# A change to a kernel

A Trainium2 kernel in Tile. Each change is traced through the code before it is run; then its result is given, and at the end why.

## The inputs

From the reference program:

~~~python
D_MODEL = 1024
BATCH = 1
SEQ = 512
DEPTH = 1
CHUNK = 64
Q_BLOCK = 128
N_MEM = 256
EPS = 1e-6
GLA_HEADS = 4
GLA_DK = D_MODEL // 16
GLA_DV = D_MODEL // 8
GLA_LOWRANK = 16
GLA_TAU = 16.0
FOX_HEADS = 8
FOX_DH = D_MODEL // 16
MEM_HEADS = 4
MEM_DH = D_MODEL // 8
D_FF = 4 * D_MODEL
N_BRANCH = 3
GLA_K = GLA_HEADS * GLA_DK
GLA_V = GLA_HEADS * GLA_DV
FOX_W = FOX_HEADS * FOX_DH
MEM_W = MEM_HEADS * MEM_DH
PROJ_SIZES = (GLA_K, GLA_K, GLA_V, GLA_V, GLA_LOWRANK, FOX_W, FOX_W, FOX_W, FOX_HEADS, MEM_W, N_BRANCH * D_MODEL)
D_IN = 2 * GLA_K + 2 * GLA_V + GLA_LOWRANK + 3 * FOX_W + FOX_HEADS + MEM_W + N_BRANCH * D_MODEL
kernel_name = "hybrid_gla_fox_memory_gated_block"
_drawn_inputs = setup_inputs
def setup_inputs(seed: int = 0) -> dict:
    key = jax.random.key(seed)
    ks = jax.random.split(key, 20)
    f32 = jnp.float32
    def nrm(k, shape, fan_in):
        return jax.random.normal(k, shape, f32) * (fan_in ** -0.5)
    def gain(k, shape):
        return 1.0 + 0.02 * jax.random.normal(k, shape, f32)
    L = DEPTH
    return {
        "x": jax.random.normal(ks[0], (BATCH, SEQ, D_MODEL), f32),
        "mem": jax.random.normal(ks[1], (BATCH, N_MEM, D_MODEL), f32),
        "g_mix": gain(ks[2], (L, D_MODEL)),
        "w_in": nrm(ks[3], (L, D_MODEL, D_IN), D_MODEL),
        "w_alpha_up": nrm(ks[4], (L, GLA_LOWRANK, GLA_K), GLA_LOWRANK),
        "b_alpha": 0.02 * jax.random.normal(ks[5], (L, GLA_K), f32),
        "b_forget": jax.random.uniform(ks[6], (L, FOX_HEADS), f32, 1.0, 5.0),
        "g_gla_head": gain(ks[7], (L, GLA_HEADS, GLA_DV)),
        "g_mem": gain(ks[8], (L, D_MODEL)),
        "w_mem_kv": nrm(ks[9], (L, D_MODEL, 2 * MEM_W), D_MODEL),
        "w_gla_o": nrm(ks[10], (L, GLA_V, D_MODEL), GLA_V),
        "w_fox_o": nrm(ks[11], (L, FOX_W, D_MODEL), FOX_W),
        "w_mem_o": nrm(ks[12], (L, MEM_W, D_MODEL), MEM_W),
        "w_out": nrm(ks[13], (L, D_MODEL, D_MODEL), D_MODEL),
        "g_ffn": gain(ks[14], (L, D_MODEL)),
        "w_ff1": nrm(ks[15], (L, D_MODEL, D_FF), D_MODEL),
        "w_ff2": nrm(ks[16], (L, D_FF, D_MODEL), D_FF),
        "g_final": gain(ks[17], (D_MODEL,)),
    }
def setup_inputs(seed=0):
    import zlib
    import numpy as np
    out = dict(_drawn_inputs(seed))
    spreads = {}
    factors = {'g_mix': 3.76,
     'b_alpha': 8.0,
     'g_gla_head': 23.076,
     'g_mem': 8.0,
     'g_ffn': 11.998,
     'g_final': 8.231}
    for name, (base, spread) in spreads.items():
        noise = np.random.default_rng([zlib.crc32(name.encode()), seed]).standard_normal(out[name].shape)
        drawn = base * np.exp(spread * noise) if base else spread * noise
        out[name] = __import__('jax').numpy.asarray(drawn.astype(out[name].dtype))
    for name, factor in factors.items():
        out[name] = (out[name] * factor).astype(out[name].dtype)
    return out
~~~

## The kernel

This version passes the check below. Parts that the changes do not touch are left out, as marked.

~~~python
from contextlib import ExitStack, contextmanager
from functools import partial
from itertools import chain, islice
import concourse.bass as bass
import concourse.tile as tile
from concourse import mybir
from concourse._compat import with_exitstack
F32 = mybir.dt.float32
F32R = mybir.dt.float32r
U8 = mybir.dt.uint8
BF16 = mybir.dt.bfloat16
AF = mybir.ActivationFunctionType
ALU = mybir.AluOpType
AX = mybir.AxisListType
P = 128
D = 1024
S = 512
M = 256
KT = D // P
NT = S // P
# ... lines 21 to 49 left out
def hybrid_block(ctx, tc, chunks, wst, memT, xT, xN, gffn, gfin, wup, cst, out):
    nc = tc.nc
    PSUM = bass.MemoryType.PSUM
    index = {c: i for i, c in enumerate(chunks)}
    uid = [0]
    def nm(s):
        uid[0] += 1
        return f"{s}_{uid[0]}"
    cp = ctx.enter_context(tc.tile_pool(name="const", bufs=1))
    wp = ctx.enter_context(tc.tile_pool(name="weights", bufs=3))
    pmm = ctx.enter_context(tc.tile_pool(name="pmm", bufs=4, space=PSUM))
    pa = ctx.enter_context(tc.tile_pool(name="pa", bufs=4, space=PSUM))
    dram = ctx.enter_context(tc.tile_pool(name="dram", bufs=1, space=bass.MemoryType.DRAM))
    def pool(name, side=None, bufs=1):
        return tc.tile_pool(name=name, bufs=bufs, side=side, reuse_waits="tile")
    def mmt(shape=None):
        return pmm.tile(shape or [P, 512], F32, tag="mm", name=nm("mm"))
    def at_(shape=None):
        return pa.tile(shape or [P, 512], F32, tag="a", name=nm("a"))
    def f(ap):
        return ap.bitcast(F32)
    cst_s = cp.tile([P, 6 * P], F32, name="cst_s")
    ones = cp.tile([P, P], F32, name="ones")
    mhalf = cp.tile([P, 8], F32, name="mhalf")
    cols_s = cp.tile([P, 24], F32, name="cols_s")
    msk_s = cp.tile([P, 2, P], U8, name="msk_s")
    wup_s = cp.tile([P, 264], F32R, name="wup_s")
    ident, tri, mids = (cst_s[:, i * P:(i + 1) * P] for i in range(3))
    cmask = cst_s[:, 5 * P:]
    gmix, ghead = cols_s[:, 0:8], cols_s[:, 16:20]
    def small(pool_, n, tag, name=None, bufs=1):
        return pool_.tile([P, LINE], F32, tag=tag, name=name or nm(tag), bufs=bufs)[:, :n]
    tsum = {(n, q): dram.tile([2 if 0 < q < 4 else 1, P, 1024], F32, name=f"T{n}_{q}") for q in range(5) for n in (1, 2, 3, 4)}
    def sum_ops():
        for n, src, add in ((1, "11", 0), (3, "12", 0), (1, "12", 1), (3, "22", 1), (2, 1, 0), (2, "22", 1), (4, 2, 0), (4, "21", 1)):
            for q in (0, 4, 1, 2, 3):
                i = index["F", q % 4, 0 if q else 1, src] if isinstance(src, str) else None
                yield tsum[n, q], tsum[src, q] if i is None else wst[i:i + (2 if 0 < q < 4 else 1)], add
    sums = [islice(sum_ops(), *x) for x in ((35,), (35, None))]
    late_on, merged, chunk_n, cast_now, low_now, hold = [], [None], [0], [None], [None], [None]
    def next_sum(after):
# ... lines 91 to 97 stand in the diff
                else:
                    d = nc.gpsimd.dma_start(to, src)
            tc.add_manual_dep(d.ins, after.name, mybir.DependencyInfo(mybir.DependencyClass.Sync, mybir.DependencyReason.DATA),
                              reason="pace")
    @contextmanager
    def in_order(*others):
        engines = (mybir.EngineType.DVE, mybir.EngineType.Activation, mybir.EngineType.SP, *others)
        traced = nc.cur_bb.bb.instructions
        last, behind = traced[-1], {}
        yield
        for i in traced[next(k for k in reversed(range(len(traced))) if traced[k] is last) + 1:]:
            if i.engine in engines:
                if i.engine in behind:
                    tc.add_manual_dep(i, behind[i.engine].name, mybir.DependencyInfo(
                        mybir.DependencyClass.NoSync, mybir.DependencyReason.DATA), reason="order")
                behind[i.engine] = i
    def load_w(key, eng=None):
        i = index[key]
        raw = wp.tile([P, 1024], F32, tag="raw", name=nm("raw"))
        (eng or nc.sync).dma_start(raw, wst[i])
        return raw
    def split_w(raw):
        hi = wp.tile([P, 1024], F32R, tag="hi", name=nm("whi"))
        lo = wp.tile([P, 1024], F32R, tag="lo", name=nm("wlo"))
        with tc.issue_after(hold[0]) if hold[0] is not None else ExitStack():
            cast = nc.scalar.copy(hi, raw)
        low_now[0] = nc.vector.tensor_tensor(lo, raw, f(hi), op=ALU.subtract).ins
        cast_now[0] = cast.ins
        next_sum(cast.ins)
        return hi, lo
    def get_w(key):
        return split_w(load_w(key))
    def mm3(ps, lh, ll, rh, rl, start, stop, on=False):
        nc.tensor.matmul(ps, lh, rh, start=start, stop=False, skip_group_check=on)
        nc.tensor.matmul(ps, lh, rl, start=False, stop=False, skip_group_check=on)
        nc.tensor.matmul(ps, ll, rh, start=False, stop=stop, skip_group_check=on)
    def gT(key, rhi, rlo, evac, n=S):
        hi, lo = (t.rearrange("p (k c) -> p k c", k=KT) for t in (get_w(key) if isinstance(key[0], str) else key))
        ps = mmt()
        for k in range(KT):
            mm3(ps[:, :n], hi[:, k, :], lo[:, k, :], rhi[:, k, :], rlo[:, k, :], k == 0, k == KT - 1)
            if k == KT - 1:
                evac(ps)
            yield
    def gN(keys, lhs, nt, mk, evac, tail=1, get=None):
# ... lines 143 to 145 left out
        for js in steps:
            ws = {j: [t.rearrange("p (k c) -> p k c", k=2) for t in (get or get_w)(keys[j])] for j in js}
            for t in range(nt):
                for j in js:
                    for kk in range(2):
                        k = 2 * j + kk
                        a, b = lhs(k, slice(t * P, (t + 1) * P))
                        mm3(pss[t], a, b, ws[j][0][:, kk, :], ws[j][1][:, kk, :], k == 0, k == 2 * n - 1)
                        if k == 2 * n - 1:
                            evac(t, pss[t])
# ... lines 156 to 160 left out
    def weave(steps, units, *gens, shares=None):
# ... lines 162 to 164 left out
        for i, st in enumerate(steps):
            st()
            due = units * sum(shares[:i + 1]) // sum(shares)
            while done < due and next(fill, fill) is not fill:
# ... lines 169 to 172 left out
    def split(hi, lo, src):
        nc.scalar.copy(hi, src)
        return nc.vector.tensor_tensor(lo, src, f(hi), op=ALU.subtract).ins
# ... lines 176 to 192 left out
    uhl = up.tile([P, 2, KT, S], F32R, tag="uhl", name="uhl")
# ... lines 194 to 198 left out
    gkT = [gp.tile([P, S], F32, name=f"gkT{j}") for j in range(2)]
    gqT = [gp.tile([P, S], F32, name=f"gqT{j}") for j in range(2)]
    gv = gp.tile([P, NT, 512], F32, name="gv")
    sg = [gp.tile([P, S], F32, name=f"sg{j}") for j in range(4)]
    ofh = [ofp.tile([P, S], F32R, name=f"ofh{j}") for j in range(4)]
    ofl = [ofp.tile([P, S], F32R, name=f"ofl{j}") for j in range(4)]
# ... lines 205 to 208 left out
    with pool("front") as fp:
# ... lines 210 to 213 left out
        xt = fp.tile([P, KT, S], F32, name="xt")
        pre = {}
        def lead(key, loads=1, parts=1, after=(None, None, None)):
# ... lines 217 to 219 left out
            for i in range(loads):
                sl = slice(i * 1024 // loads, (i + 1) * 1024 // loads)
                with behind(after[0]):
                    d = nc.sync.dma_start(raw[:, sl], wst[index[key]][:, sl]).ins
            for i in range(parts):
                sl = slice(i * 1024 // parts, (i + 1) * 1024 // parts)
                with behind(after[1]):
                    a = nc.scalar.copy(hi[:, sl], raw[:, sl]).ins
                with behind(after[2]):
                    v = nc.vector.tensor_tensor(lo[:, sl], raw[:, sl], f(hi[:, sl]), op=ALU.subtract).ins
                after = yield d, a, v
        def behind(ins):
            return tc.issue_after(ins) if ins is not None else ExitStack()
# ... lines 233 to 241 left out
        def mem_load(eng, j, end=0, after=None):
            n = 2 * M
            at = j and j * P * n + P * 24
            with behind(after):
                return eng.dma_start(mem_s[:, (3 - j) * n:(4 - j) * n + end],
                                     memT[at:at + P * (n + end)].rearrange("(p c) -> p c", p=P)).ins
        mem_load(nc.scalar, 0, 24)
        d = mem_load(nc.scalar, 1)
        with tc.issue_after(d):
            act = nc.scalar.activation(warm, warm, AF.Exp).ins
        vec, load = None, None
        for j in range(4):
            parts = None
            if j > 1:
                load = mem_load(nc.sync, j, after=load)
            for k in (2 * j, 2 * j + 1):
                with behind(act):
                    act = nc.scalar.mul(mxh[:, k, :], memr[:, KT - 1 - k, :], gmem[:, k:k + 1]).ins
                with behind(vec):
                    vec = nc.vector.scalar_tensor_tensor(mxl[:, k, :], memr[:, KT - 1 - k, :], gmem[:, k:k + 1], f(mxh[:, k, :]),
                                                         op0=ALU.mult, op1=ALU.subtract).ins
                if parts is None:
                    parts = lead(chunks[j], 1 if j else 2, 2, (load, act, vec))
                    load, act, vec = next(parts)
                else:
                    _, act, vec = parts.send((None, act, vec))
# ... lines 268 to 272 left out
        next(lead(chunks[4], after=(load, act, vec)))
# ... lines 274 to 276 left out
        def x_square(j):
            sq = fp.tile([P, 2, S], F32, tag="xsq", name=nm("xsq"), bufs=3)
# ... lines 279 to 282 left out
            sqs.append(sq)
# ... lines 284 to 351 left out
        run(islice(mv, 8))
        low = lead_w(chunks[7], vraws[1])
# ... lines 354 to 357 left out
        power = nc.gpsimd.tensor_tensor(rx, ms, mhalf[:, :NT], op=ALU.pow).ins
        tc.add_manual_dep(low().ins, power.name, mybir.DependencyInfo(mybir.DependencyClass.Sync, mybir.DependencyReason.DATA),
                          reason="rest")
        k_copies(range(4))
        run(islice(mv, 2))
# ... lines 363 to 389 left out
        run(islice(mv, 4))
# ... lines 391 to 419 left out
    with pool("fox") as xp:
        gaT = xp.tile([P, S], F32R, tag="oT", name="gaT")
        def ga_evac(ps):
            hold[0] = nc.scalar.activation(gaT, ps, AF.Identity, bias=cols_s[:, 20:21]).ins
            nc.vector.tensor_tensor(gaT[64:96], ps[64:96], f(gaT[64:96]), op=ALU.subtract)
        def proj(c, evac):
            return gT(("T", "w_in", c), uhi, ulo, evac)
# ... lines 427 to 436 left out
        def decay_logs():
# ... lines 438 to 444 left out
            e = nc.scalar.activation(ab, ab, AF.Exp, scale=-1.0).ins
            with tc.issue_after(e):
                for t in range(NT):
                    e = nc.scalar.activation(sg[t][:, :256], sg[t][:, :256], AF.Exp, scale=-1.0).ins
            with tc.issue_after(e):
                e = nc.scalar.activation(ab, ab, AF.Ln, bias=1.0).ins
# ... lines 451 to 481 left out
        def fox_pair(j):
            QK[j] = [xp.tile([P, S], F32R, tag=g, name=nm(g), bufs=2) for g in ("Qh", "Ql", "Kh", "Kl")]
            qh, ql, kh, kl = QK[j]
            def q_evac(ps):
                nc.scalar.mul(qh, ps, 0.125)
                pend.append(lambda: nc.vector.scalar_tensor_tensor(ql, ps, 0.125, f(qh), op0=ALU.mult, op1=ALU.subtract))
            def k_evac(ps):
                nc.scalar.copy(kh, ps)
                pend.append(lambda: nc.vector.tensor_tensor(kl, ps, f(kh), op=ALU.subtract))
# ... lines 491 to 493 left out
        def first_pair():
            evacs = fox_pair(0)
            ws = [[x.rearrange("p (k c) -> p k c", k=KT) for x in pre[chunks[n]]] for n in (8, 9)]
            pss = [mmt() for _ in range(2)]
            for k in range(KT):
                for u in (uhi, ulo):
                    if k == 0:
                        run(islice(mv, 1))
                    for w, ps in zip(ws, pss):
# ... lines 503 to 509 left out
            for w, ps, evac in zip(ws, pss, evacs):
                for k in range(KT):
                    nc.tensor.matmul(ps, w[1][:, k, :], uhi[:, k, :], start=False, stop=k == KT - 1)
                evac(ps)
        pend = []
        def low_parts(after=None):
            with tc.issue_after(after) if after is not None else ExitStack():
                for op in pend:
                    op()
            pend.clear()
        live, rows = {}, {}
# ... lines 521 to 579 left out
        def fox_values(h):
# ... lines 581 to 589 left out
            th = xp.tile([P, S], F32, tag="th", name=nm("th"))
            nc.scalar.copy(th[a], po[b])
            if e == 0:
                live["o"] = xp.tile([P, S], F32, tag="oT", name=nm("oT"))
            oT = live["o"]
            nc.vector.tensor_tensor(oT[a], po[a], th[a], op=ALU.add)
# ... lines 596 to 603 left out
        def v_chunks(c, evac):
            return gN([("N", "w_in", 2 * j, c) for j in range(4)], of(uhi, ulo), NT, mmt, evac)
# ... lines 606 to 609 left out
        run(islice(fv, 16))
        decay_sums()
        run(islice(fv, 4))
# ... lines 613 to 615 left out
        run(islice(fv, 5))
# ... lines 617 to 633 left out
        steps.append((V_, 7, 0))
# ... lines 635 to 639 left out
    mp = mst.enter_context(pool("merge", side="right"))
    acc = [mp.tile([P, D], F32, name=f"acc{t}") for t in range(NT)]
    ogp = mst.enter_context(pool("ogla", side="right"))
    xsp = mst.enter_context(pool("sums", side="right"))
    omst = ExitStack()
    omp = omst.enter_context(pool("omem", side="right"))
    omt = [omp.tile([P, 2, S], F32R, tag=f"om{j}", name=f"om{j}") for j in range(4)]
# ... lines 647 to 649 left out
    def outputs(wo, oh, ol, to):
        for c in range(2):
            ws = [[x.rearrange("p (k c) -> p k c", k=2) for x in get_w(("N", wo, 2 * j, 512 * c))] for j in range(2)]
            for t in range(NT):
                ps = mmt()
                sl = slice(t * P, t * P + P)
                for k in range(4):
                    mm3(ps, oh[k][:, sl], ol[k][:, sl], ws[k // 2][0][:, k % 2, :], ws[k // 2][1][:, k % 2, :], k == 0, k == 3)
                    if k == 3:
                        nc.scalar.copy(half_of(to[t], c), ps)
                    yield
    def gla_g(j, pool_, tag):
        def evac(ps):
            tt = pool_.tile([P, S], F32, tag=tag, name=nm("tt"))
            nc.scalar.activation(tt, ps, AF.Tanh, scale=0.5)
            nc.vector.scalar_tensor_tensor(sg[j], tt, 1.0, ps, op0=ALU.add, op1=ALU.mult)
            nc.vector.tensor_scalar(sg[j], sg[j], ghead[:, j:j + 1], 0.5, op0=ALU.mult, op1=ALU.mult)
        return proj(OFF["gg"] + P * j, evac)
# ... lines 668 to 678 left out
    with pool("mematt") as ap:
        sc = float(P) ** -0.5
        st = {}
        def mem_q(h):
            def evac(ps):
                st["q", h] = [ap.tile([P, S], F32R, tag=g, name=nm(g), bufs=2) for g in ("qh", "ql")]
                split(*st["q", h], ps)
            return proj(OFF["mq"] + P * h, evac)
# ... lines 687 to 709 left out
        def mem_turn(h):
            Pm = st["p", h]
            ph, pl = st["t", h] = [ap.tile([P, 2, S], F32R, tag=g, name=nm(g), bufs=1) for g in ("ph", "pl")]
# ... lines 713 to 728 left out
        weave([partial(fn, i) for fn, i, _ in steps], 48, gla_g(0, mp, "th"), gla_g(1, mp, "th"),
# ... lines 730 to 734 left out
    ogt = [ogp.tile([P, 2, S], F32R, tag=f"og{j}", name=f"og{j}") for j in range(4)]
# ... lines 736 to 740 left out
    with pool("gla") as lp:
# ... lines 742 to 744 left out
        def decays(j):
# ... lines 746 to 759 left out
            kn = lp.tile([P, S], F32, tag="kn", name=nm("kn"))
            kp = lp.tile([P, S], F32, tag="kp", name=nm("kp"))
            kn_ins = nc.vector.tensor_tensor(kn, gkT[j], en, op=ALU.mult).ins
            with tc.issue_after(kn_ins):
                qp, qn = (lp.tile([P, S], F32, tag=g, name=nm(g), bufs=2) for g in ("qpos", "qneg"))
# ... lines 765 to 827 left out
        def gla_turn(h):
# ... lines 829 to 832 left out
            og = lp.tile([P, S], F32, tag="og", name=nm("og"))
# ... lines 834 to 836 left out
        def gate_ready(n):
            ready.append(get_w(gate_key("gate_fox", 1, n)))
        def u_left(n, x):
            to = [omp.tile([P, 1024], F32R, tag=f"om{j}", name=nm("s")) for j in ((0, 1) if n == 1 else (2, 3))]
            lefts[n] = [t.rearrange("p (k t) -> p k t", k=4) for t in to]
# ... lines 842 to 848 left out
            (decays, (0,), 13), (key_turn, (0,), 5), (gla_scores, (0,), 2), (decays, (1,), 9), (key_turn, (1,), 4),
            (gla_values, (0,), 3), (gla_scores, (1,), 5), (gla_turn, (0,), 0), (gla_turn, (1,), 4), (gla_values, (1,), 10),
            (u_lefts, (), 0), (gate_ready, (0,), 0), (gla_turn, (2,), 6), (gate_ready, (1,), 0), (gla_turn, (3,), 0))
        weave([partial(fn, *a) for fn, a, _ in steps], 64, gla_k(1), gla_q(1),
              outputs("w_mem_o", omh, oml, ymem), gla_g(2, lp, "og"), gla_g(3, lp, "og"), shares=[n for *_, n in steps])
    gst.close()
    hp = ctx.enter_context(pool("h"))
    def h_tile(t, name):
        return hp.tile([P, D], F32, tag=f"h{t}", name=nm(name))
    hss = small(hp, 2 * NT, "hss").rearrange("p (t c) -> p t c", c=2)
    def sumsq(sq, src, t, c, n):
        nc.scalar.activation(sq, src[:, 512 * c:512 * c + 512], AF.Square, accum_out=hss[:, t, n:n + 1])
        if n == 0:
            nc.vector.tensor_scalar(hss[:, t, 0:1], hss[:, t, 0:1], 1.0 / D, EPS, op0=ALU.mult, op1=ALU.add)
    def rms_tile(pool_, t):
        ms = pool_.tile([P, 1], F32, tag="ms", name=nm("ms"), bufs=2)
        r = pool_.tile([P, 1], F32, tag="rr", name=nm("rr"), bufs=2)
        nc.vector.tensor_scalar(ms, hss[:, t, 1:2], 1.0 / D, hss[:, t, 0:1], op0=ALU.mult, op1=ALU.add)
        nc.gpsimd.tensor_tensor(r, ms, mhalf[:, :1], op=ALU.pow)
        return r
    late = ExitStack()
    with pool("outp") as op_:
        def own_tile(i, g):
            return op_.tile([P, 1024], F32R, tag=f"f{i}{g}", name=nm(f"f{i}{g}"))
        quad = lambda t: t.rearrange("p (k t) -> p k t", k=4)
        S1, S4 = (lefts[n] for n in (1, 4))
        S2 = [quad(own_tile(1, g)) for g in "hl"]
        S3 = [t[:, 0:4, 256:512] for t in (uhi, ulo)]
        GATE = {1: [t[:, 0:4, 0:256] for t in (uhi, ulo)], 2: [t[:, 4:8, 0:256] for t in (uhi, ulo)],
                4: [t[:, 4:8, 256:512] for t in (uhi, ulo)], 5: S1, 6: S2, 3: S4, 7: S3}
        def left(to, raw):
            nc.scalar.copy(to[0], raw)
            nc.vector.tensor_tensor(to[1], raw, f(to[0]), op=ALU.subtract)
        def vec(to, x, y, op=ALU.add):
            return nc.vector.tensor_tensor(to, x, y, op=op).ins
        GATES = ("gate_fox", "gate_mem", "gate_gla")
        ORDER = (1, 2, 5, 3, 6, 7, 4)
        rounds = [(g, n) for g in range(3) for n in ORDER]
        rounds[-1:] = [("Y", 1), (2, 4), ("Y", 0), ("O", 1), ("O", 0)]
# ... lines 888 to 894 stand in the diff
            g, n = r
            raws[r, c] = load_w({"Y": ("N", "w_gla_o", 2 * c, 512 * n), "O": ("N", "w_out", 4 * n + 2 * c, 0)}[g] if g in ("Y", "O")
                                else gate_key(GATES[g], n, c))
        def load_sum(g, n, other):
            nc.sync.dma_start(sum_tile(g, n, other), wst[index[gate_key(GATES[g], "12" if other else "11", n)]])
        def plus(g, n, other, b):
            nc.gpsimd.dma_start(sum_tile(g, n, other), wst[index[gate_key(GATES[g], b, n)]], accum_op=ALU.add)
        def source(r, c):
            return raws[r, c] if (r, c) in raws else sum_tile(r[0], c, r[1] == 7)
        def pair_tiles():
            split_n[0] += 1
            if split_n[0] % 4:
                return [wp.tile([P, 1024], F32R, tag=x, name=nm(x)) for x in ("hi", "lo")]
            return [own_tile(0, x) for x in "hl"]
        def high(r, c):
            ws[r, c] = pair_tiles()
            next_sum(nc.scalar.copy(ws[r, c][0], source(r, c)).ins)
        def low(r, c):
            hi, lo = ws[r, c]
            nc.vector.tensor_tensor(lo, source(r, c), f(hi), op=ALU.subtract)
            if r[0] not in ("Y", "O") and r[1] in (1, 5, 6) and r != (0, 1):
                plus(r[0], c, 0, {1: "12", 5: "22", 6: "21"}[r[1]])
        def mms(r, t):
            g, n = r
            if g in ("Y", "O"):
                lh, ll = (ogh, ogl) if g == "Y" else ([x[:, 4 * n + k] for k in range(4)] for x in (mh, ml))
                if t == 0 and r != ("O", 0):
                    wide[g, n] = [(at_ if g == "O" or n else mmt)() for _ in range(NT)]
                ps = wide[g, n or int(g == "O")][t]
                start, stop = r != ("O", 0), r != ("O", 1)
            else:
                lh, ll = ([x[:, k] for k in range(4)] for x in GATE[n])
                if t == 0 and n in (1, 2, 5):
                    cur[n] = [(at_ if n == 2 else mmt)() for _ in range(2)]
                ps = cur[{1: 1, 6: 1, 7: 1, 4: 1, 2: 2, 5: 5, 3: 5}[n]][t]
                start, stop = n in (1, 2, 5), True
            for c in range(2):
                wh, wl = (x.rearrange("p (k c) -> p k c", k=2) for x in ws[r, c])
                for k in range(2):
                    kk = 2 * c + k
# ... lines 935 to 947 stand in the diff
                last_merge(n, t)
            if g == "O" and n == 0:
                res_evac(0)(t, wide["O", 1][t])
            if n == 1 and g in (0, 1, 2):
                if t == 0:
                    th[g, 0, 0] = buffer(0)
                nc.scalar.copy(th[g, 0, 0][:, t], cur[1][t])
            if n == 2:
                vec(th[g, 0, 0][:, t], th[g, 0, 0][:, t], cur[2][t])
                tanh(g, 0, 0, t)
            if n == 5:
                if t == 0:
                    th[g, 1, 1] = buffer(1)
                nc.scalar.copy(th[g, 1, 1][:, t], cur[5][t])
            if n == 6:
                if t == 0:
                    th[g, 0, 1] = buffer(2)
                x = th[g, 0, 1][:, t]
                nc.scalar.copy(x, cur[1][t])
                vec(x, cur[5][t], x, ALU.subtract)
                tanh(g, 0, 1, t)
            if n == 7:
                x = th[g, 1, 1][:, t]
                vec(x, x, cur[1][t], ALU.subtract)
# ... lines 972 to 978 stand in the diff
        def merge(g, i, c, half):
            t = 2 * i + half
            x, a = th[g, i, c][:, half], half_of(acc[t], c)
            if g == 0:
# ... lines 983 to 989 stand in the diff
            vec(a, a, x)
        def turn(t, c):
            pt = (at_ if c else mmt)([P, 4, P])
            for k in range(4):
                nc.tensor.transpose(pt[:, k, :], half_of(acc[t], c)[:, k * P:(k + 1) * P], ident)
            h, l = (x[:, 4 * c:4 * c + 4, spans[t]] for x in (mh, ml))
            nc.scalar.mul(h, pt, 0.5)
            nc.vector.scalar_tensor_tensor(l, pt, 0.5, f(h), op0=ALU.mult, op1=ALU.subtract)
        def sum_three():
            x = xsum[2]
            nc.vector.scalar_tensor_tensor(x, x, -1.0, A22[0], op0=ALU.mult, op1=ALU.subtract)
            vec(x, x, A22[1], ALU.subtract)
        def res_evac(c):
            def go(t, ps):
                cs = slice(512 * c, 512 * c + 512)
                added[t] = nc.vector.tensor_tensor(hN[t][:, cs], hN[t][:, cs], ps, op=ALU.add).ins
                sumsq(unp[0].tile([P, 512], F32, tag="hsq", name=nm("hsq"), bufs=2), hN[t], t, c, c)
                if c == 1:
                    r = rms_tile(unp[0], t)
                    un[t] = unp[0].tile([P, D], F32, tag="un", name=nm("un"), bufs=2)
                    for g in range(2):
                        gs_ = slice(512 * g, 512 * g + 512)
                        scaled[t] = nc.vector.scalar_tensor_tensor(un[t][:, gs_], hN[t][:, gs_], r, gf[:, gs_],
                                                                   op0=ALU.mult, op1=ALU.mult).ins
            return go
        unp, un, added, scaled = [], {}, {}, {}
        at_round = {r: i for i, r in enumerate(rounds)}
        loads, early, after = {}, {}, {}
        def at(when, key, fn, *args, shift=0):
            when.setdefault(max(0, at_round[key] + shift), []).append((fn, args))
        for g in range(3):
            for c in range(2):
                at(loads, (g, 1), get, (g, 2), c, shift=-3)
            for c in range(2):
                at(loads, (g, 1), get, (g, 3), c, shift=c)
                at(loads, (g, 5), plus, g, c, 1, "22")
                if g < 2:
                    at(loads, (g, 7), load_sum, g + 1, c, 0)
                    at(loads, (g, 4), load_sum, g + 1, c, 1)
        for r, back in ((("Y", 1), -4), (("Y", 0), -2), (("O", 1), -2), (("O", 0), -2)):
            for c in range(2):
                at(loads, r, get, r, c, shift=back)
        for r, fn, *args in (((0, 5), left, S2, xsum[2]), ((0, 5), sum_three),
                             ((0, 6), left, S3, xsum[2])):
            at(early if r[1] == 6 else after, r, fn, *args)
        def go(when, i):
            for fn, args in when.get(i, []):
                fn(*args)
        ws.update({((0, 1), n): w for n, w in enumerate(ready)})
        split_n[0] = 2
        mh = ml = None
        hN, now = [], [rounds[0]]
        with in_order(mybir.EngineType.Pool):
            for other in range(2):
                for n in range(2):
                    load_sum(0, n, other)
            for n in range(2):
                plus(0, n, 0, "12")
            for i, r in enumerate(rounds):
                now[0] = r
                if r == (2, 7):
                    omst.close()
                    mhp = late.enter_context(pool("mhl"))
                    mh, ml = (mhp.tile([P, KT, S], F32R, name=x) for x in ("mh", "ml"))
                if r == ("Y", 0):
                    hN += [h_tile(t, "h") for t in range(NT)]
                    gf = hp.tile([P, D], F32, tag="gf", name="gf")
                    for t in (2, 3, 0, 1):
                        nc.sync.dma_start(hN[t], xN[t * P:(t + 1) * P, :])
                    nc.sync.dma_start(gf, gffn)
                if r == ("O", 0):
                    mst.close()
                    unp.append(late.enter_context(pool("un")))
# ... lines 1063 to 1088 stand in the diff
        b11, b12 = ([bp.tile([P, 1024], F32, name=f"b{n}{i}") for i in range(2)] for n in ("11", "12"))
        plain = {(0, 0): b11[0], (0, 1): b11[1], (1, 0): b12[0], (1, 1): b12[1]}
        own_n = [0]
        def own_w(key):
            hi, lo = (own_tile(own_n[0] % 4, g) for g in "hl")
            own_n[0] += 1
            split(hi, lo, load_w(key))
            return hi, lo
        def out_w(key):
            return own_w(key) if key[2] < 4 else get_w(key)
        c1 = gN([("N", "w_out", 2 * j, 512) for j in range(4)], of(mh, ml), NT, mmt, res_evac(1), tail=4, get=out_w)
        run(islice(c1, 24))
        with tc.issue_after(cast_now[0]), tc.issue_after(low_now[0]):
            ws = [own_w(("F", 0, 0, b)) for b in ("11", "21")]
        def u2_turn(t):
            for g in range(2):
                pt = at_([P, 4, P])
                for k in range(4):
                    nc.tensor.transpose(pt[:, k, :], un[t][:, (4 * g + k) * P:(4 * g + k + 1) * P], ident)
                sl = slice(t % 2 * P, t % 2 * P + P)
                if g or t < 2:
                    last = split(*(x[:, 2 * g + t // 2, :, sl] for x in u2), pt)
                copy = nc.scalar.copy(plain[t // 2, g].rearrange("p (k t) -> p k t", k=4)[:, :, sl], pt).ins
            return last, copy
        U2 = {1: (u2, 0), 2: (u2, 2), 3: (u2, 1), 4: (u2, 3)}
        def first_mms(n, w, ps, go=None, low_last=False):
            wh, wl = (t.rearrange("p (a k c) -> p a k c", a=2, k=4) for t in w)
            (uh, ul), s = U2[n]
            def mm(a, k, x, y, start, stop):
                nc.tensor.matmul(ps[:, a, :], x[:, a, k, :], y[:, s, k, :], start=start, stop=stop, skip_group_check=go is not None)
            for low in range(1 + low_last):
                for a in range(2):
                    for k in range(4):
                        if not low:
                            mm(a, k, wh, uh, k == 0 if go is None else go and a == k == 0, False)
                            mm(a, k, wh, ul, False, False)
                        if low or not low_last:
                            mm(a, k, wl, uh, False, k == 3 and (go is None or a == 1))
                        yield
        banks = [[mmt([P, 2, 256]) for _ in range(2)] for _ in range(2)]
        u2_turn(0)
        run(islice(c1, 5))
# ... lines 1131 to 1133 left out
        run(first_mms(1, ws[0], banks[0][0], True))
        rest = first_mms(2, ws[1], banks[0][1], True)
        run(islice(rest, 4))
# ... lines 1137 to 1140 left out
    with pool("ff") as yp:
# ... lines 1142 to 1148 left out
        held = {}
        def scratch():
            return yp.tile([P, S], F32, tag="sq", name=nm("sq"), bufs=2)
        def sub(to, x, y, op=ALU.subtract):
            return nc.vector.tensor_tensor(to, x, y, op=op).ins
        def add(to, x, op=ALU.add):
            return nc.vector.tensor_tensor(to, to, x, op=op).ins
        split_now = [None, None]
        def split_b(raw):
            hi, lo = (wp.tile([P, 1024], F32R, tag=g, name=nm(g)) for g in ("hi", "lo"))
            split_now[0] = nc.scalar.copy(hi, raw).ins
            split_now[1] = nc.vector.tensor_tensor(lo, raw, f(hi), op=ALU.subtract).ins
            return hi, lo
        load_n = [0]
        def fetch(src):
            load_n[0] += 1
            raw = (yp if load_n[0] % 4 == 0 else wp).tile([P, 1024], F32, tag="raw", name=nm("raw"))
            nc.sync.dma_start(raw, src)
            return raw
        def ring(src):
            return split_b(fetch(src))
# ... lines 1170 to 1172 left out
        def left(i, slot, src):
            split(ch[i][:, slot, :], cl[i][:, slot, :], src)
# ... lines 1175 to 1187 left out
        def first_quarter():
# ... lines 1189 to 1192 left out
            raws, ws = {}, {}
            def get(n, i):
                raws[n, i] = fetch(block(0, n, i))
            def high(n, i):
                hi, lo = (wp.tile([P, 1024], F32R, tag=g, name=nm(g)) for g in ("hi", "lo"))
                ws[n, i] = hi, lo
                nc.scalar.copy(hi, raws[n, i])
            def low(n, i):
                hi, lo = ws[n, i]
                return nc.vector.tensor_tensor(lo, raws[n, i], f(hi), op=ALU.subtract).ins
            def mms(n, i):
                run(first_mms(n, ws[n, i], banks[i][n in (2, 5, 3)], n in (1, 2, 5), True))
            def part(x, src, lows=False):
                x = [z.rearrange("p k t -> p (k t)") for z in x]
                if not lows:
                    nc.scalar.copy(x[0], src)
                else:
                    nc.vector.tensor_tensor(x[1], src, f(x[0]), op=ALU.subtract)
            sums = [[x[:, n] for x in u2s] for n in range(3)]
            fours = [[x[:, 1, 2 * k:2 * k + 2, :] for x in u2] for k in range(2)]
            def left_high(i, slot, src):
                nc.scalar.copy(ch[i][:, slot, :], src)
            def left_low(i, slot, src):
                nc.vector.tensor_tensor(cl[i][:, slot, :], src, f(ch[i][:, slot, :]), op=ALU.subtract)
            for n, behind in ((1, added[3]), (2, scaled[3])):
                get(n, 1)
                high(n, 1)
# ... lines 1220 to 1225 left out
            with tc.issue_after(norm_end[0]), tc.issue_after(norm_end[1]), in_order():
                nc.scalar.copy(o11[0], flat[0][1])
                sub(b_22, b_21, b_22)
                high(5, 0)
                add(o11[0], flat[0][0])
                part(sums[0], b_22)
                low(5, 0)
                get(6, 0)
                part(sums[0], b_22, True)
# ... lines 1235 to 1238 left out
                high(5, 1)
                nc.scalar.copy(o11[1], flat[1][1])
                left_high(0, 0, o11[0])
                part(sums[1], b_11)
# ... lines 1243 to 1245 left out
                part(sums[1], b_11, True)
                high(6, 0)
# ... lines 1248 to 1251 left out
                high(6, 1)
# ... lines 1253 to 1262 left out
                high(3, 0)
# ... lines 1264 to 1272 left out
                part(sums[2], b_21)
                part(sums[2], b_21, True)
                high(3, 1)
# ... lines 1276 to 1278 left out
                high(7, 0)
# ... lines 1280 to 1290 left out
                high(7, 1)
# ... lines 1292 to 1296 left out
                high(4, 0)
# ... lines 1298 to 1302 left out
                high(4, 1)
# ... lines 1304 to 1310 left out
                def second(n, i, ps):
                    w = [x.rearrange("p (k c) -> p k c", k=2) for x in ws[n, 2 + i]]
# ... lines 1313 to 1318 left out
                for i in range(2):
                    raws[1, 2 + i] = raws[5, 2 + i] = b11[i]
                high(1, 2)
                low(1, 2)
                square(0)
                high(1, 3)
# ... lines 1325 to 1330 left out
                high(2, 2)
# ... lines 1332 to 1336 left out
                high(2, 3)
# ... lines 1338 to 1345 left out
                high(5, 2)
# ... lines 1347 to 1350 left out
                high(5, 3)
# ... lines 1352 to 1359 left out
            def rest():
                for t in range(2):
                    evac(0, 2, t, two[t])
# ... lines 1363 to 1390 left out
        def joint_product(n, w, to):
            wh, wl = (t.rearrange("p (a k c) -> p a k c", a=2, k=4) for t in w)
            u = u2j[:, :, 0] if n == 1 else u2sj[:, :, 0]
            for a in range(2):
# ... lines 1395 to 1398 left out
                x = to[:, 256 * a:256 * a + 256]
# ... lines 1400 to 1412 left out
        def evac(q, n, t, ps):
            if n in (1, 2):
                add(C(0, 0, t), ps)
            if n == 3:
                add(C(0, 1, t), ps)
            if n == 6:
                add(C(0, 1, t), ps, ALU.subtract)
                if q == 0:
                    nc.scalar.copy(R7[t], ps)
                else:
                    add(R7[t], ps)
            if n == 7:
                add(R7[t], ps)
            if n == 4:
                add(C(1, 0, t), ps)
        CHAIN = (3, 6, 7, 4)
        LEFT = {1: 0, 2: 1, 5: 2, 3: 0, 6: 3, 7: 1, 4: 2}
        def load_blocks(q):
            for b, to in (("11", b11), ("12", b12)):
                for i in range(2):
                    last = nc.sync.dma_start(to[i], wst[index["B", q, i, b]]).ins
            return last
        def factor_raw(q, n, i):
            if n in (2, 3):
                return fetch(wst[index["B", q, i, {2: "21", 3: "22"}[n]]])
            to, x = {1: (b11, None), 5: (b11, "12"), 6: (b11, "22"), 7: (b12, "22"), 4: (b11, "21")}[n]
            if x is not None:
                nc.gpsimd.dma_start(to[i], wst[index["B", q, i, x]], accum_op=ALU.add)
            return to[i]
        def second_mms(q, n, js, ps, w, ts=range(2), cols=slice(0, 512), fresh=None):
            keep, on = n in (1, 5), q == NQ - 1 and n in CHAIN
            first, end = fresh or (not (keep and q or on), not keep or q == NQ - 1)
            for t in ts:
# ... lines 1446 to 1450 left out
                if q < NQ - 1 and js[-1] == 1 and not keep and (q or n != 2):
                    evac(q, n, t, ps[t])
# ... lines 1453 to 1470 left out
        def last_product():
            q = NQ - 1
            ws, raws, two = {}, {}, [mmt() for _ in range(2)]
            one, five = held[1], held[5]
            def get(n, i):
                raws[n, i] = factor_raw(q, n, i)
            def high(n, i):
                ws[n, i] = [wp.tile([P, 1024], F32R, tag=g, name=nm(g)) for g in ("hi", "lo")]
                nc.scalar.copy(ws[n, i][0], raws[n, i])
            def low(n, i):
                hi, lo = ws[n, i]
                nc.vector.tensor_tensor(lo, raws[n, i], f(hi), op=ALU.subtract)
            def mms(n, *js, to=None, **kw):
                w = {i: [x.rearrange("p (k c) -> p k c", k=2) for x in ws[n, i]] for i in js}
                second_mms(q, n, js, to or {2: two, 5: five, 3: five}.get(n, one), w, **kw)
            def left_high(i, slot, src):
                nc.scalar.copy(ch[i][:, slot, :], src)
            def left_low(i, slot, src):
                nc.vector.tensor_tensor(cl[i][:, slot, :], src, f(ch[i][:, slot, :]), op=ALU.subtract)
# ... lines 1490 to 1516 left out
            with in_order():
                for i in range(2):
                    high(1, i)
# ... lines 1520 to 1523 left out
                high(2, 0)
# ... lines 1525 to 1530 left out
                high(2, 1)
# ... lines 1532 to 1537 left out
                high(5, 0)
# ... lines 1539 to 1542 left out
                high(5, 1)
# ... lines 1544 to 1551 left out
                high(3, 0)
# ... lines 1553 to 1556 left out
                high(3, 1)
# ... lines 1558 to 1564 left out
                high(6, 0)
# ... lines 1566 to 1570 left out
                high(6, 1)
# ... lines 1572 to 1577 left out
                high(7, 0)
# ... lines 1579 to 1584 left out
                high(7, 1)
# ... lines 1586 to 1591 left out
                high(4, 0)
# ... lines 1593 to 1601 left out
                high(4, 1)
# ... lines 1603 to 1619 left out
                mms(4, 0, 1, ts=[1], to=[None, one[1][:, :256]], cols=slice(0, 256))
# ... lines 1621 to 1626 left out
                mms(4, 0, 1, ts=[1], to=[None, rest], cols=slice(256, 512), fresh=(True, True))
# ... lines 1628 to 1701 left out
    same = (s // 64) == (t // 64)
# ... lines 1703 to 1717 left out
def build(chunks, arrays):
# ... lines 1719 to 1722 left out
    out = nc.dram_tensor("out_0_dram", (S, D), F32, kind="ExternalOutput").ap()
# ... lines 1724 to 1727 left out
def kernel(**inputs):
# ... lines 1729 to 1732 left out
    return r.results[0]["out_0_dram"].reshape(1, S, D)
~~~

## The check

Each version is built for the chip and then run in the instruction-level simulator with its race detector on. The run must end, and the outputs must be finite and agree with the reference within bounds. A version can fail by a data race, a semaphore race, a deadlock, NaN or inf, wrong values, a read of memory that it has not written, or a refusal by the build. The simulator fills memory that was never written with NaN and refuses most reads of bytes that still belong to an earlier tile. Tile gives a tile its slot at its first write; tiles of one tag take their slots in the order in which the code first writes them, while other ready work may be reordered; a deadlock over slots is found when the kernel is built.

## Change 1, to the kernel above

~~~diff
--- before.py
+++ after.py
@@ -91,7 +91,7 @@
         chunk_n[0] += 1
         if chunk_n[0] <= 7:
             return
-        for to, src, add_ in islice(sums[len(late_on)], 1 if late_on or chunk_n[0] <= 14 else 2):
+        for to, src, add_ in islice(sums[len(late_on)], 2 if chunk_n[0] <= 16 else 1):
             with tc.issue_after(merged[0]) if late_on else ExitStack():
                 if add_:
                     d = nc.gpsimd.dma_start(to, src, accum_op=ALU.add, max_dma_last_dim=8192)
@@ -888,7 +888,7 @@
         pair = [[h_tile(2 * m + n, "wb") for n in range(2)] for m in range(2)]
         def sum_tile(g, n, other):
             return pair[(g + other) % 2][n]
-        raws, ws, cur, th, wide, todo = {}, {}, {}, {}, {}, []
+        raws, ws, cur, th, wide, todo, bent = {}, {}, {}, {}, {}, [], []
         spans = [slice(t * P, t * P + P) for t in range(NT)]
         split_n = [0]
         def get(r, c):
@@ -935,13 +935,17 @@
                     mm3(ps, lh[kk][:, spans[t]], ll[kk][:, spans[t]], wh[:, k, :], wl[:, k, :], start and kk == 0, stop and kk == 3,
                         g not in ("Y", "O"))
         def buffer(m):
-            return op_.tile([P, 2, S], F32, tag=f"ct{m}" if m < 2 else "f3h", name=nm("ct"))
+            return op_.tile([P, 2, S], F32, tag=("ct0", "ct1", "f3h", "f2h")[m], name=nm("ct"))
         def tanh(g, i, c, t):
             x = th[g, i, c]
             if t:
+                bent.append((x, (g, i, c)))
+        def bend():
+            for x, to in bent:
                 nc.scalar.activation(x, x, AF.Tanh, scale=0.5)
-                if g < 2:
-                    todo.extend((g, i, c, t) for t in range(2))
+                if to[0] < 2:
+                    todo.extend((*to, t) for t in range(2))
+            bent.clear()
         def evac(r, t):
             g, n = r
             if g == "Y":
@@ -972,7 +976,7 @@
                 tanh(g, 1, 1, t)
             if n == 4:
                 if t == 0:
-                    th[g, 1, 0] = buffer(2)
+                    th[g, 1, 0] = buffer(3)
                 nc.scalar.activation(th[g, 1, 0][:, t], cur[1][t], AF.Tanh, scale=0.5)
                 if g < 2:
                     todo.append((g, 1, 0, t))
@@ -983,7 +987,7 @@
                 nc.vector.scalar_tensor_tensor(a, x, 1.0, a, op0=ALU.add, op1=ALU.mult)
             else:
                 nc.vector.scalar_tensor_tensor(x, x, 1.0, half_of(ymem[t], c), op0=ALU.add, op1=ALU.mult)
-                merged[0] = nc.gpsimd.tensor_tensor(a, a, x, op=ALU.add).ins
+                merged[0] = vec(a, a, x)
         def last_merge(c, t):
             x, a = th[2, t // 2, c][:, t % 2], half_of(acc[t], c)
             nc.vector.scalar_tensor_tensor(x, x, 1.0, wide["Y", c][t], op0=ALU.add, op1=ALU.mult)
@@ -1063,26 +1067,29 @@
                 go(loads, i)
                 go(early, i)
                 n = NT if r[0] in ("Y", "O") else 2
-                parts, due = todo[:2], [(r2, c) for r2 in rounds[i + 1:i + 2] for c in range(2)]
-                del todo[:2]
+                parts, due = todo[:1], [(r2, c) for r2 in rounds[i + 1:i + 2] for c in range(2)]
+                del todo[:1]
+                for x in parts:
+                    merge(*x)
+                if i:
+                    evac(rounds[i - 1], NT - 1 if rounds[i - 1][0] in ("Y", "O") else 1)
                 for t in range(n):
                     mms(r, t)
-                    if t:
+                    if t == 0:
+                        for x in due:
+                            high(*x)
+                            low(*x)
+                        bend()
+                        go(after, i)
+                        if r == (2, 7):
+                            late_on.append(1)
+                    else:
                         evac(r, t - 1)
                     if r == ("Y", 0):
                         turn(t, 1)
                     if r == ("O", 1):
                         turn(t, 0)
-                    if t == 0:
-                        for x in parts:
-                            merge(*x)
-                        for x in due:
-                            high(*x)
-                            low(*x)
-                        go(after, i)
-                        if r == (2, 7):
-                            late_on.append(1)
-                evac(r, n - 1)
+            evac(r, n - 1)
         u2j = up.tile([P, 2, 4, 4, 256], F32R, tag="uhl", name="u2")
         u2 = [u2j[:, i] for i in range(2)]
         bp = ctx.enter_context(pool("blocks", side="right"))
~~~

### Trace

1. The hunks in diff order.
   - `next_sum`: two DRAM sum steps per call while `chunk_n[0] <= 16`, otherwise one, whatever `late_on` holds.
   - New list `bent`.
   - `buffer(m)`: tags ct0, ct1, f3h, f2h.
   - `tanh` only records the tile. `bend()` runs the activation and fills `todo`.
   - `th[g, 1, 0]` moves from `buffer(2)` to `buffer(3)`.
   - The second merge step goes from Pool to DVE.
   - Round loop: one merge per round, at its head. The last evac of round i-1 moves into round i before its matmuls. `bend()` runs after `mms(r, 0)`. A final evac follows the loop.

2. Sum steps. `sums[0]` has 35 items. Calls 8 to 16 take 9*2 = 18, and the remaining 17 end at call 33. Before, 7*2 = 14 left 21, ending at call 35. `sums[1]` holds the last 5 of 40. `late_on` is set in round 19 after that round's highs. The highs for rounds 21 to 24 come later and give 8 calls, more than 5. The DRAM tiles belong to Tile, which orders load, accumulate and read. This closes.

3. `issue_after(merged[0])` now names a DVE instruction while the body issues a Pool DMA. The helper adds edges only for instructions on that engine, so it adds none. The Sync dependency on `after.name` still paces the DMA, and data dependencies are separate. Only an ordering preference is lost.

4. Operands of `vec(a, a, x)`: `acc` and `th` are F32 SBUF tiles of equal width, and DVE may take both. DVE runs the preceding write of x, and Tile still inserts the wait that the Trainium skill ("VectorE: DVE Perf Modes") requires for a same-engine read after write. Legal.

5. Round numbers. g=0 has rounds 0..6 for n = 1,2,5,3,6,7,4; g=1 has 7..13; g=2 has 14..19 without n=4. Then (Y,1)=20, (2,4)=21, (Y,0)=22, (O,1)=23, (O,0)=24.

6. Queue of merges, with (g,i,c) and half. In g=0, n=2 finishes its evac in round 2, so 000 joins after that round's pop. It is popped in 3 and 4. Round 5 pops nothing, because 001 joins in 5. Round 6 pops 001,0 and round 7 pops 001,1. 011 joins in 6; 010,0 joins in 6 and 010,1 in 7. Rounds 8, 9 pop 011; rounds 10, 11 pop 010. For g=1, 100 joins in 9 and is popped in 12, 13. 101 joins in 12 and is popped in 14, 15. 111 joins in 13 and is popped in 16, 17. 110 joins in 13 and 14 and is popped in 18, 19. g=2 adds none. All 16 merges are done by round 19.

7. Are slots reused before old merges? ct0: new first writes in rounds 7 and 14, old merges end in 4 and 13. f3h: new in 11 and 18, old merges end in 7 and 15. f2h: new in 13 and 21, old end in 11 and 19. ct1: new in 9, old ends at the head of 9. The next ct1 is first written in round 16 by `nc.scalar.copy(th[g, 1, 1][:, t], cur[5][t])`, while merge 111,1 is written in round 17. This is a real inversion in code order.

8. Does that inversion close a cycle? The copy on Activation waits for release of the old ct1 tile, hence for merge 111,1 on DVE. That merge stands at the head of round 17, before `evac(16, 1)`. Its DVE predecessors are round 16's merge 111,0, the evac of (15,1), and two `low` calls. The n=5 evac has no DVE work. The `low` calls need the `high` copies, which stand before the blocked copy on Activation. The merge's own inputs are x, bent in round 13, and earlier acc and ymem values. `in_order` chains each engine only with itself, with no edge from DVE to the waiting copy. PE work of round 17 into cur[5] waits on the copy, but no merge input comes from it. So DVE can run the merge, release the slot, and let Activation go on. No cycle.

9. The old tile cannot be overwritten early either: the release depends on all accessors, and `merge` finds x under key (1,1,1), distinct from (2,1,1). Values stay right.

10. PSUM at the shifted evacs. Round 4 (n=6): evac half 0 after `mms(r, 1)`, half 1 at the head of round 5 before `mms` of n=7 adds to cur[1]. The n=1, 7 and 4 cases match. `cur` is replaced only in `mms` at t == 0, after the previous evac. For n=6, cur[5] already includes n=3, and the next cur[5] comes in the next g. Each partial sum is read before the following product enters. Each DVE subtraction has one PSUM input.

11. Tail. Round 20 begins with evac of (2,7) half 1, then `mms`, then `bend()`, which applies tanh to 211. `last_merge(1, 0)` comes after at t=1. `last_merge(1, 3)` is at the head of round 21, and `turn(t, 1)` reads acc in 22. Half 1 of (2,4) is evacuated at the head of 22, before `last_merge(0, t)`. `last_merge(0, 3)` is at the head of 23, before `turn(0, 0)`. Round 24 evacuates (O,1) half 3, for which no printed evac branch applies. The trailing evac gives `res_evac(0)` its t=3.

12. Banks in the tail. (Y,1) takes four `a` slots, released by the evacs ending at the head of 21. Round 22's (Y,0) takes four `mm` slots after cur[1] and cur[5] have been read. Its turns use `a`. (O,1) takes four `a` slots once those turns are read, and its turns use `mm` after `last_merge(0, 3)`. Each release precedes its claim in code order.

13. Tag f2h: is it new space? `own_tile(own_n[0] % 4, g)` already uses f2h in this pool at 4096 bytes, and [P, 2, 512] F32 is also 4096 bytes. No growth. Its later writers follow `last_merge(0, t)`.

14. Pools closing. `omst.close()` runs at the head of round 19, and now merge 110,1 in round 19 follows it, reading `ymem`. Before, merging ended in round 14. The printed lines show acc in `mp`, closed only at round 24; the allocation of `ymem` is left out. If it sat in `omp`, the read would follow the close. No printed line says so, so this stays open.

15. Weighing. The riskiest printed access is the ct1 claim in round 16 ahead of merge 111,1. It closes because that merge is the first DVE work of round 17 and the release counts every accessor. The unseen home of `ymem` keeps some doubt. The forecast is that the version builds, runs and agrees.

Verdict before the run: it passes the check (chance of passing: 72 in 100).

### Result

The version passed the check. It also gave the right result on a Trainium2 chip.

## Why change 1 passed

A near version deadlocked:

~~~text
DeadlockException: Deadlock detected!
Tile raw_571_3607 (needed by I-3608, InstDMACopy from kernel.py::117) is waiting for a slot of tag 'raw' of pool 'weights' (bufs=3); all of that tag's slots are held by raw_547_3444, raw_548_3446, raw_563_3566.
Tile ct_562_3564 (needed by I-3565, InstActivation from kernel.py::980) is waiting for a slot of tag 'f3h' of pool 'outp' (bufs=1); all of that tag's slots are held by ct_553_3481.
If the tiles on a line above must be live at the same time, raise bufs= for their tag or give some of them another tag.
  line 1738, in kernel: nc = build(chunks, arrays)
  line 1731, in build: with tile.TileContext(nc, schedule_with_timeline_sim=True) as tc:
~~~

From that version to this one:

~~~diff
--- before.py
+++ after.py
@@ -936,5 +936,5 @@
                         g not in ("Y", "O"))
         def buffer(m):
-            return op_.tile([P, 2, S], F32, tag=f"ct{m}" if m < 2 else "f3h", name=nm("ct"))
+            return op_.tile([P, 2, S], F32, tag=("ct0", "ct1", "f3h", "f2h")[m], name=nm("ct"))
         def tanh(g, i, c, t):
             x = th[g, i, c]
@@ -977,5 +977,5 @@
             if n == 4:
                 if t == 0:
-                    th[g, 1, 0] = buffer(2)
+                    th[g, 1, 0] = buffer(3)
                 nc.scalar.activation(th[g, 1, 0][:, t], cur[1][t], AF.Tanh, scale=0.5)
                 if g < 2:
@@ -1070,11 +1070,11 @@
                 parts, due = todo[:1], [(r2, c) for r2 in rounds[i + 1:i + 2] for c in range(2)]
                 del todo[:1]
+                for x in parts:
+                    merge(*x)
+                if i:
+                    evac(rounds[i - 1], NT - 1 if rounds[i - 1][0] in ("Y", "O") else 1)
                 for t in range(n):
                     mms(r, t)
                     if t == 0:
-                        for x in parts:
-                            merge(*x)
-                        if i:
-                            evac(rounds[i - 1], NT - 1 if rounds[i - 1][0] in ("Y", "O") else 1)
                         for x in due:
                             high(*x)
~~~

The likeliest break is a slot claimed on Activation before its old tile's last merge on DVE, because `in_order` chains each engine. In the near version, n=6 and n=4 both used `f3h`, matching the message: `ct_562_3564`, needed by an InstActivation, waits on `ct_553_3481`.

The message does not name the round; g=1 is likely. There n=4 first writes in round 13, but the merges of `th[1, 0, 1]` are in rounds 14 and 15. Round 14's `low` calls stand before the second merge and need `high` copies queued behind the blocked activation. That closes the cycle; the `raw` line fits those stuck copies.

`buffer(3)` gives n=4 `f2h`, whose old merges end in rounds 11 and 19, before writes in 13 and 21. `f3h` is then claimed in 11 and 18, after merges in 7 and 15. The inverted `ct1` claim (16 against 17) holds because that merge is round 17's first DVE work.

Moving `evac(rounds[i - 1], ...)` ahead of `mms` also matters: otherwise `mms` of n=1 rebinds `cur[1]` before the n=4 half 1 evac reads it. That fault was hidden by the deadlock; not run.

The rule comes from code and message: a slot's claim must not precede, through engine order, the release it awaits.

The trace in hindsight. Steps 6 to 8 decided it: the merge queue was run by hand (16 pops, in rounds 3, 4 and 6 to 19), each claim was set against its old tile's last merge, and the one inversion, `ct1`, was followed through both engine queues. Recounted, these hold. Step 10 also closed the `cur` rebinding with "after the previous evac".

Step 2 is false about the version before the change. The removed line `1 if late_on or chunk_n[0] <= 14 else 2` takes one item in each of calls 8 to 14, so 7 items, and then two per call for the other 28, ending at call 28 and not at 35. The change therefore ends `sums[0]` five calls later, not two earlier. The count for the new version, ending at call 33, is right, and the verdict did not rest on the comparison. Step 14 rested on a left-out allocation of `ymem`; the pass settles for the checker that the late merge in round 19 is safe after `omst.close()`. The trace did not say why n=4 needed a tag apart from n=6, though its `f3h` and `f2h` figures contain the answer.

To carry over. When merges are delayed in a kernel with per-engine order edges, list for each tag the round of every first write and of the old tile's last reader; for an inversion, check whether that reader sits behind work that needs the blocked engine. Check too that a delayed read of a dictionary entry comes before its rebinding.
